# A change to a kernel

A Trainium2 kernel in raw Bass. Each change is traced through the code before it is run; then its result is given, and at the end why.

## The inputs

From the reference program:

~~~python
D_MODEL = 1024
BATCH = 1
SEQ = 256
DEPTH = 1
CTX_LEN = 256
GRID_W = 64
D_MIX = D_MODEL
RW_WIDTH = D_MIX // 2
RW_HEAD = 64
RW_HEADS = RW_WIDTH // RW_HEAD
DECAY_LORA = 64
AAA_LORA = 64
MLA_WIDTH = D_MIX - RW_WIDTH
MLA_HEADS = 8
QK_NOPE = 64
QK_ROPE = 32
QK_DIM = QK_NOPE + QK_ROPE
V_HEAD = MLA_WIDTH // MLA_HEADS
Q_LORA = 384
KV_LORA = 256
AXIS_DIM = QK_ROPE // 2
ROPE_THETA = 10000.0
Q_BLOCK = 128
NORM_EPS = 1e-6
LNX_EPS = 64e-5
ATTN_SCALE = QK_DIM ** -0.5
N_SHIFT = 3 * RW_WIDTH + 2 * DECAY_LORA + 2 * AAA_LORA
MLA_LAT = Q_LORA + KV_LORA + QK_ROPE
D_IN = N_SHIFT + RW_WIDTH + MLA_LAT + MLA_WIDTH
SPLITS = (N_SHIFT, N_SHIFT + RW_WIDTH, N_SHIFT + RW_WIDTH + MLA_LAT)
DEPTH_2 = 2
CHUNK = 64
N_META = 16
N_HEADS = 8
N_KV_HEADS = 2
HEAD_DIM = 128
KV_GROUP = N_HEADS // N_KV_HEADS
ATTN_WIDTH = N_HEADS * HEAD_DIM
IDX_HEADS = 8
IDX_DIM = 64
TOPK_MAX = 256
Q_BLOCK_2 = 64
RNN_WIDTH = D_MODEL
RNN_BLOCKS = 8
RNN_BLOCK_DIM = RNN_WIDTH // RNN_BLOCKS
def setup_inputs(seed=0):
    out = dict(first_inputs(seed))
    for name, value in second_inputs(seed + 1).items():
        if name != "x":
            out[name + "_2"] = value
    return out
def setup_inputs(seed=0):
    import zlib
    import numpy as np
    out = dict(_drawn_inputs(seed))
    spreads = {}
    factors = {'rw_w2': 7.85,
     'rw_a0': 3.393,
     'rw_kk': 3.256,
     'rw_ka': 3.158,
     'rw_lnx_g': 2.97,
     'rw_lnx_b': 4.525,
     'mla_q_norm_g': 8.0,
     'mla_kv_norm_g': 5.397,
     'mix_norm_g_2': 2.793,
     'q_norm_g_2': 8.0,
     'k_norm_g_2': 8.0,
     'rnn_ba_2': 8.0,
     'rnn_bx_2': 8.0,
     'conv_dw_b_2': 4.258,
     'conv_ln_g_2': 6.856,
     'conv_ln_b_2': 6.216,
     'ffn_norm_g_2': 4.344}
    for name, (base, spread) in spreads.items():
        noise = np.random.default_rng([zlib.crc32(name.encode()), seed]).standard_normal(out[name].shape)
        drawn = base * np.exp(spread * noise) if base else spread * noise
        out[name] = jnp.asarray(drawn.astype(out[name].dtype))
    for name, factor in factors.items():
        out[name] = (out[name] * factor).astype(out[name].dtype)
    return out
~~~

## The kernel

This version passes the check below. Parts that the changes do not touch are left out, as marked.

~~~python
from contextlib import ExitStack
import numpy as np
import concourse.bass as bass
from concourse import mybir
F32 = mybir.dt.float32
ALU = mybir.AluOpType
ACT = mybir.ActivationFunctionType
AX_X = mybir.AxisListType.X
P = 128
D = 1024
KD = D // P
TX = 256
T1 = 2 * TX
META = 16
T2 = TX + META
EPS = 1e-6
LNX_EPS = 64e-5
CH = 64
NCH = T1 // CH
MLA_SCALE = 96 ** -0.5
DECAY = float(np.exp(-0.5))
ATT_SCALE = P ** -0.5
IDX_SCALE = 512 ** -0.5
TOPK = 64
BIG = 1e30
TAKEN = -3e38
LAYERS = 2
FT = 22
RING = 4
SLOT = 2048
ARENA = 39168
ADA, WIN, LORA, UQ, UKV, WO1, N1 = 0, 12, 26, 27, 29, 30, 34
(QI_S, KW_S, Q_S, K_S, V_S, XR_S, CV_S, GA_S, YG_S, GT_S, OR_S, OA_S, OC_S, WO_S, FF_S, DN_S, N2) = (
    0, 2, 3, 7, 8, 9, 13, 21, 22, 26, 38, 42, 46, 50, 54, 76, 87)
QI_M, KI_M, WI_M, Q_M, K_M, V_M, XR_M, CV_M, GA_M, YG_M, GT_M, END_M = (
    0, 4, 5, 6, 14, 16, 19, 27, 43, 59, 67, 91)
QT = [(0, META), (META, P), (META + P, P)]
KT = [(0, P), (P, P), (2 * P, T2 - 2 * P)]
CONST0 = [("ident", 128), ("ones", 128)]
CONST1 = [("blk", 128), ("perm32", 32), ("mcos", TX), ("msin", TX), ("mask", 256),
          ("lev", 768), ("restart", T1), ("eye", CH)]
CONST2 = [("perm128", 128), ("perm64", 128), ("cosa", T2), ("sina", T2), ("cosi", T2), ("sini", T2),
          ("adm", 3 * T2)]
PARAM1 = [("norm_g", 8), ("ada_b", 24), ("c", 16), ("mu", 28), ("w0", 8), ("a0", 8), ("kk", 4), ("ka", 4),
          ("rk", 4), ("lnx_g", 4), ("lnx_b", 4), ("q_g", 3), ("kv_g", 2), ("final_g", 8)]
PARAM2 = [("mix_g", 8), ("q_g", 1), ("k_g", 1), ("conv_w", 32), ("conv_b", 8), ("ba", 8), ("bx", 8),
          ("lam", 8), ("dw_w", 248), ("dw_b", 8), ("ln_g", 8), ("ln_b", 8), ("ffn_g", 8)]
def total(spec):
    return sum(n for _, n in spec)
def place(spec, name):
    at = 0
    for known, n in spec:
        if known == name:
            return at, n
        at += n
    raise KeyError(name)
def over(ap, n):
    return ap.unsqueeze(1).broadcast_to((ap.shape[0], n, ap.shape[1]))
def along(ap, n):
    return ap.unsqueeze(2).broadcast_to((ap.shape[0], ap.shape[1], n))
def build(nc, x_h, const0_h, const1_h, const2_h, param1_h, param2_h, meta_h, w1_h, w2_h, out_h):
    with ExitStack() as ctx:
        def sb(name, shape):
            return ctx.enter_context(nc.sbuf_tensor(name, shape, F32))
        def sem(name):
            return ctx.enter_context(nc.semaphore(name))
        PS = ctx.enter_context(nc.psum_tensor("PS", [P, 8, 512], F32))
        ring = sb("ring", [P, RING, SLOT])
        c0 = sb("c0", [P, total(CONST0)])
        cst = sb("cst", [P, max(total(CONST1), total(CONST2))])
        par = sb("par", [P, total(PARAM1)])
        par2 = sb("par2", [P, LAYERS, total(PARAM2)])
        H = sb("H", [P, KD, T2])
        smalls = sb("smalls", [P, 256])
        arena = sb("arena", [P, ARENA])
        def shaped(v, *shape):
            if len(shape) == 1:
                return v
            names = "abcde"[:len(shape)]
            return v.rearrange(f"p ({' '.join(names)}) -> p {' '.join(names)}",
                               **{names[i]: shape[i] for i in range(len(shape))})
        def cut(base, *shape):
            n = int(np.prod(shape))
            assert base + n <= ARENA, (base, n)
            return shaped(arena[:, base:base + n], *shape)
        def small(base, *shape):
            n = int(np.prod(shape))
            assert base + n <= 256, (base, n)
            return shaped(smalls[:, base:base + n], *shape)
        def const(buffer, spec, name, *shape):
            at, n = place(spec, name)
            return shaped(buffer[:, at:at + n], *(shape or (n,)))
        ident, ones = const(c0, CONST0, "ident"), const(c0, CONST0, "ones")
        blk, perm32 = const(cst, CONST1, "blk"), const(cst, CONST1, "perm32")
        mcos, msin = const(cst, CONST1, "mcos"), const(cst, CONST1, "msin")
        mask, lev = const(cst, CONST1, "mask", 2, 128), const(cst, CONST1, "lev", 2, 6, CH)
        restart, eye = const(cst, CONST1, "restart"), const(cst, CONST1, "eye")
        norm_g, ada_b = const(par, PARAM1, "norm_g"), const(par, PARAM1, "ada_b")
        c_in, mu = const(par, PARAM1, "c"), const(par, PARAM1, "mu", 2, 14)
        w0, a0 = const(par, PARAM1, "w0", 2, 4), const(par, PARAM1, "a0", 2, 4)
        kk_g, ka, rk = const(par, PARAM1, "kk"), const(par, PARAM1, "ka"), const(par, PARAM1, "rk")
        lnx_g, lnx_b = const(par, PARAM1, "lnx_g"), const(par, PARAM1, "lnx_b")
        mq_g, mkv_g, final_g = (const(par, PARAM1, n) for n in ("q_g", "kv_g", "final_g"))
        XT = cut(0, KD, T1)
        KK = XT[:, :, 0:TX]
        REST = cut(4096, 11, TX)
        KVL = cut(6912, 3, T1)
        HT = cut(24832, KD, T1)
        ROWS = cut(33024, 24 * P)
        SQ1 = cut(12544, KD, T1)
        USH = cut(16640, 14, T1)
        SH = cut(8448, 14, T1)
        BON = cut(8448 + 12 * T1, 4, TX)
        KDS = cut(15616, 4, TX)
        BKF = cut(16640, 2, 4, NCH, 2, CH)
        ARF = cut(24832, 2, 4, NCH, 2, CH)
        YF = cut(8448, 2, 4, T1)
        DECAYS, GATES = (cut(20736, 4, T1), cut(28928, 4, T1)), (cut(22784, 4, T1), cut(30976, 4, T1))
        TA, TB, TC = (cut(33024 + i * 2048, 4, T1) for i in range(3))
        QM, KM, VM = cut(24832, 8, TX), cut(26880, 8, T1), cut(30976, 4, 512)
        PTM, PM, MT1 = cut(33024, 2, 4, TX), cut(35072, 4, 512), cut(35072, 3, 512)
        LSQ, LSK = cut(28928, 3, TX), cut(29696, 2, T1)
        lent = ring[:, :, :].rearrange("p a b -> p (a b)")
        def lend(i, *shape):
            return shaped(lent[:, 512 * i:512 * i + int(np.prod(shape))], *shape)
        VT, XL = lend(0, NCH, 4, CH), lend(4, 5, 2, 4, CH)
        ZW, AS, P1 = lend(9, 2, 2, 2, 4, CH), lend(13, 2, 4, CH), lend(14, 2, 4, CH)
        RH, BKN = lend(15, 2, 4, CH), cut(33024, 2, 2, 4, 128)
        MKA, MRB, MRK = cut(35072, 2, 2, 4, CH), cut(36096, 2, 2, 4, CH), cut(37120, 2, 2, 4, CH)
        ST, US, SP = cut(38144, 2, 2, 4, CH), cut(6912, 2, 4, CH), cut(7424, 2, 4, CH)
        SC, MOD, G1 = small(0, KD, 2), small(16, 24, 2), small(64, KD, 2)
        C0, KA1, PC, TOT = small(80, 14), small(96, 4), small(100, 2, 4, NCH), small(164, 4, NCH)
        EPSN = small(252, 2)
        MNEG, MSUM, MRS = small(204, 16), small(220, 16), small(236, 16)
        perm128, perm64 = const(cst, CONST2, "perm128"), const(cst, CONST2, "perm64")
        cosa, sina, cosi, sini = (const(cst, CONST2, n) for n in ("cosa", "sina", "cosi", "sini"))
        adm = const(cst, CONST2, "adm", 3, T2)
        q2 = [{n: const(par2[:, l, :], PARAM2, n) for n, _ in PARAM2} for l in range(LAYERS)]
        conv_w = [const(par2[:, l, :], PARAM2, "conv_w", KD, 4) for l in range(LAYERS)]
        dw_w = [const(par2[:, l, :], PARAM2, "dw_w", KD, 31) for l in range(LAYERS)]
        NT = cut(0, KD, T2)
        AT = cut(0, KD, T2)
# ... lines 143 to 147 left out
        XR = cut(7024, KD, T2 + 3)
        YG = cut(9224, KD, T2)
        CVA = cut(11400, KD, T2 + 30)
        CVG = cut(13816, KD, T2)
        GT = cut(15992, 24, T2)
        FA = cut(15992, FT, T2)
        ISC = cut(22520, 2, T2)
        BI = cut(23064, 2, T2)
        SB = cut(23608, 4, T2)
        PT = cut(24696, 3, 8, T2)
        U4, RG, IG = cut(31224, KD, T2), cut(33400, KD, T2), cut(35576, KD, T2)
        TQ = cut(37752, 4, T2)
        SQ2, RS2 = cut(24696, KD, T2), cut(26872, KD, T2)
        RL = cut(29048, 4, T2)
        MG = RG
        MTB = IG
        SG = cut(22520, 2, T2)
        WI, M8 = small(0, 2, 8), small(16, 8)
        NM, SM, RSM = small(24, 4), small(28, 4), small(32, 4)
        CF, NCF, L1, L2, L3, L4 = (small(40 + 8 * i, 8) for i in range(6))
        EPSB = small(96, 1)
        CSQ = cut(11400, KD, T2)
        consts_in, consts1_in, params_in, x_in = (
            sem("consts_in"), sem("consts1_in"), sem("params_in"), sem("x_in"))
# ... lines 172 to 186 left out
        shifted, tanh_ready, lora_made, gates_ready, logs_ready, exps_ready, dir_ready = (
            sem("shifted"), sem("tanh_ready"), sem("lora_made"), sem("gates_ready"),
            sem("logs_ready"), sem("exps_ready"), sem("dir_ready"))
# ... lines 190 to 195 left out
        SCAN_COUNTS = dict(
# ... lines 197 to 200 left out
        SCAN = [dict(zip(SCAN_COUNTS, zeroed[d * len(SCAN_COUNTS):])) for d in range(2)]
        SPENT = 2 * list(SCAN_COUNTS.values())
# ... lines 203 to 206 left out
        def weights(n, *shape):
            return shaped(ring[:, n % RING, 0:int(np.prod(shape))], *shape)
        def slot_wait(pe, n):
            pe.wait_ge(slot_in[n % RING], 16 * (n // RING + 1))
        def halves(h):
            return slice(64 * h, 64 * h + 64)
        def by_chunk(ap):
            return ap.rearrange("p c (n t) -> p (c n) t", t=CH)
        def slots_of(ap, s):
            return ap[:, :, :, s, :].rearrange("p c n t -> p (c n) t")
        def two(ap):
            return ap.rearrange("p c (b t) -> p (c b) t", b=2)
        WIN_TILES = []
# ... lines 220 to 230 left out
        def keep_mla(act, j):
            act.wait_ge(mpt_made, j + 1)
            h, t = divmod(j, 2)
            if h >= 2 and t == 0:
                act.wait_ge(mo_made, h - 1)
            nc.scalar.activation(PTM[:, h % 2, :, P * t:P * t + P],
                                 PS[:, 6 + j % 2, :].rearrange("p (s q) -> p s q", s=4),
                                 ACT.Copy).then_inc(mpt_kept, 1)
        def mla_product(pe, h):
            pe.wait_ge(mpt_kept, 2 * h + 2)
            if h >= 2:
                pe.wait_ge(mo_kept, h - 1)
            for s in range(4):
                last = nc.tensor.matmul(PS[halves(h % 2), h % 2, 0:TX], VM[:, s, 64 * h:64 * h + 64],
                                        PTM[:, h % 2, s, :], start=s == 0, stop=s == 3)
            last.then_inc(mo_made, 1)
        def mla_out(dve, h):
            dve.wait_ge(mo_made, h + 1)
            o = REST[halves(h % 2), 7 + h // 2, :]
            nc.vector.tensor_tensor(o, o, PS[halves(h % 2), h % 2, 0:TX], ALU.mult).then_inc(mo_kept, 1)
        KSQ, RSK = cut(30136, 2, T2), cut(30680, 2, T2)
        consts2_in, params2_in, block1_over = sem("consts2_in"), sem("params2_in"), sem("block1_over")
        out_in = sem("out_in")
        LAYER_COUNTS = dict(
# ... lines 255 to 260 left out
        L = dict(zip(LAYER_COUNTS, zeroed))
        BASE = [{name: l * n + (SPENT[i] if i < len(SPENT) else 0) for i, (name, n) in enumerate(LAYER_COUNTS.items())}
                for l in range(LAYERS)]
        def slot_of(l, n):
            return N1 + l * N2 + n
        def lslot(l, n, *shape):
            return shaped(ring[:, slot_of(l, n) % RING, :], *shape)
        def lslot_wait(pe, l, n):
            pe.wait_ge(slot_in[slot_of(l, n) % RING], 16 * (slot_of(l, n) // RING + 1))
        def first_token(l):
            return META if l == LAYERS - 1 else 0
        def rounds(l):
            return [(t, g) for t in range(3) for g in range(2) if t or l < LAYERS - 1]
        def slot_free(sp, n):
# ... lines 275 to 280 left out
            else:
                l, i = divmod(n - N1, N2)
                B = BASE[l]
# ... lines 284 to 295 left out
        def sync_layers(sp):
            for n in range(N1, N1 + LAYERS * N2):
                slot_free(sp, n - RING)
                sp.dma_start(ring[:, n % RING, :], w2_h[(n - N1) // N2, (n - N1) % N2]).then_inc(slot_in[n % RING], 16)
            for f in range(0, KD, 2):
                sp.wait_ge(L["h_added"], BASE[LAYERS - 1]["h_added"] + f + 2)
                sp.dma_start(out_h[:, f:f + 2, :], H[:, f:f + 2, META:T2]).then_inc(out_in, 16)
            sp.wait_ge(out_in, 16 * KD // 2)
        def tensor_layers(pe, l):
            mm = nc.tensor.matmul
            B, NW = BASE[l], slice(0, T2)
            NQ = slice(first_token(l), T2)
            def sum_tiles(src, bank, n, done):
                for k in range(n):
                    last = mm(PS[:, bank, NQ], ones, src[:, k, NQ], start=k == 0, stop=k == n - 1)
                last.then_inc(done, 1)
            def norm_sums(nth, bank, nw):
                for k in range(KD):
                    pe.wait_ge(L["sq"], B["sq"] + KD * nth + k + 1)
                    last = mm(PS[:, bank, nw], ones, SQ2[:, k, nw], start=k == 0, stop=k == KD - 1)
                last.then_inc(L["sums"], 1)
            def project(n, m, nw):
                lslot_wait(pe, l, n)
                for f in range(2):
                    if m + f >= 4:
                        pe.wait_ge(L["kept"], B["kept"] + m + f - 3)
                    for k in range(KD):
                        if m + f == 0:
                            pe.wait_ge(L["normed"], B["normed"] + k + 1)
                        last = mm(PS[:, (m + f) % 4, nw], lslot(l, n, KD, 256)[:, k, P * f:P * f + P], NT[:, k, nw],
                                  start=k == 0, stop=k == KD - 1)
                    last.then_inc(L["made"], 1)
# ... lines 328 to 359 left out
            pe.wait_ge(L["iroped"], B["iroped"] + 1)
            mm(PS[:, 4, NW], perm64, KIb, start=True, stop=True).then_inc(L["iswap2"], 1)
            pe.wait_ge(L["qk_sq"], B["qk_sq"] + 1)
            pe.wait_ge(L["iroped"], B["iroped"] + 2)
# ... lines 364 to 406 left out
            R = rounds(l)
# ... lines 408 to 495 left out
        def scalar_layers(act, l):
# ... lines 497 to 499 left out
            NQ = slice(Q0, T2)
            def keep(m, out, func, src=None, nw=NQ, **more):
                act.wait_ge(L["made"], B["made"] + m + 1)
                a(out, PS[:, m % 4, nw] if src is None else src, func, **more).then_inc(L["kept"], 1)
            def inverse_root(out, sums, n, done):
                a(out, sums, ACT.Ln, bias=EPSB, scale=1.0 / n)
                nc.scalar.drain()
                a(out, out, ACT.Exp, scale=-0.5).then_inc(done, 1)
# ... lines 508 to 577 left out
            R = rounds(l)
# ... lines 579 to 620 left out
        def vector_layers(dve, l):
# ... lines 622 to 626 left out
            NQ = slice(Q0, T2)
            def norm_model(gain, nth):
                dve.wait_ge(L["root"], B["root"] + nth)
                for k in range(KD):
                    stt(NT[:, k, :], H[:, k, :], gain[:, k:k + 1], RS2[:, 0, :], ALU.mult, ALU.mult
                        ).then_inc(L["normed"], 1)
            def conv_start(c):
                dve.wait_ge(L["kept"], B["kept"] + CV_M + 4 * (c // 2) + 2 + c % 2 + 1)
                tt(CVA[:, c, 30:], CVA[:, c, 30:], CVG[:, c, :], ALU.mult)
                dr()
                ts(CVG[:, c, NQ], CVA[:, c, Q0:T2], dw_w[l][:, c, 0:1], q2l["dw_b"][:, c:c + 1], ALU.mult, ALU.add)
                dr()
            def conv_taps(c, lo, hi):
                for j in range(lo, hi):
                    stt(CVG[:, c, NQ], CVA[:, c, j + Q0:j + T2], dw_w[l][:, c, j:j + 1], CVG[:, c, NQ],
                        ALU.mult, ALU.add)
                    dr()
            def conv_work(lo, hi):
                for n in range(lo, hi):
                    c, j = 2 + n // 31, n % 31
                    if j == 0:
                        conv_start(c)
                    else:
                        conv_taps(c, j, j + 1)
# ... lines 651 to 749 left out
            R = rounds(l)
            each = 156 // len(R)
            for r, (t, g) in enumerate(R):
# ... lines 753 to 759 left out
                dr()
                v.tensor_reduce(NM[0:rows], s, axis=AX_X, op=ALU.max, negate=True).then_inc(L["max"], 1)
                conv_work(each * r, each * r + 4)
                dve.wait_ge(L["exp"], B["exp"] + r + 1)
# ... lines 764 to 770 left out
        def vector_branches(dve, l):
# ... lines 772 to 775 left out
            NQ = slice(first_token(l), T2)
            for i in range(32):
# ... lines 778 to 782 left out
                if i == 9:
                    dve.wait_ge(L["conv_root"], B["conv_root"] + 1)
                    tt(CVG[:, :, NQ], CVG[:, :, NQ], over(TQ[:, 0, NQ], 8), ALU.mult).then_inc(L["conv_normed"], 1)
                dve.wait_ge(L["br_made"], B["br_made"] + i + 1)
                made = PS[:, i % 4, NQ]
# ... lines 788 to 810 left out
        def chunk_at(d, n):
            return n if d == 0 else (3 - n if n < 4 else 11 - n)
        def heads(c):
            return slice(CH * c, CH * c + CH)
        def tensor_scan(pe):
            mm = nc.tensor.matmul
            each = [(q, h) for q in range(4) for h in range(2)]
            def first_products(n, d):
                S, c = SCAN[d], chunk_at(d, n)
                if n:
                    pe.wait_ge(S["p_kept"], 5 * n)
                for q, h in each:
                    last = mm(PS[halves(h), 4 * d, heads(q)], ARF[halves(h), d, q, c, 0, :], BKF[halves(h), d, q, c, h, :],
                              start=True, stop=True)
                last.then_inc(S["a_made"], 1)
# ... lines 826 to 842 left out
            def turn(n, d):
                S, c = SCAN[d], chunk_at(d, n)
                pe.wait_ge(S["b_kept"], n + 1)
                for q in range(4):
                    last = nc.tensor.transpose(PS[:, 4 * d + 2, P * q:P * q + P],
                                               BKF[:, d, q, c, :, :].rearrange("p s t -> p (s t)"), ident)
                last.then_inc(S["t_made"], 1)
            def level(n, l, d):
                S = SCAN[d]
                pe.wait_ge(S["xl_ready"], 5 * n + l)
                pe.wait_ge(S["z_ready"], 6 * n + l)
                for q, h in each:
                    last = mm(PS[halves(h), 4 * d, heads(q)], XL[halves(h), l - 1, d, q, :], ZW[halves(h), n % 2, d, 0, q, :],
                              start=True, stop=True)
                last.then_inc(S["p_made"], 1)
            def widen(n, l, d):
                S = SCAN[d]
                if l == 1:
                    pe.wait_ge(S["b_kept"], n + 1)
                pe.wait_ge(S["p_kept"], 5 * n + l)
                for q, h in each:
                    w, p = ZW[halves(h), n % 2, d, 1, q, :], P1[halves(h), d, q, :]
                    last = mm(PS[halves(h), 4 * d + 1, heads(q)], w, p, start=True, stop=True)
                    if l < 5:
                        last = mm(PS[halves(h), 4 * d + 1, heads(4 + q)], p, w, start=True, stop=True)
                last.then_inc(S["zw_made"], 1)
            def value_part(m, d):
                S, c, par = SCAN[d], chunk_at(d, m), m % 2
                pe.wait_ge(S["b_kept"], m + 1)
                if m:
                    pe.wait_ge(S["s_kept"], m)
                for q, h in each:
                    o = halves(1 - h)
                    last = mm(PS[halves(h), 4 * d + 3, heads(q)], MKA[o, par, d, q, :], VT[o, c, q, :],
                              start=q == 0, stop=m == 0 and q == 3)
                last.then_inc(S["v_made"], 1)
            def state_part(m, d):
                S, c = SCAN[d], chunk_at(d, m)
                pe.wait_ge(S["v_made"], m + 1)
                for q, h in each:
                    last = mm(PS[halves(h), 4 * d + 3, heads(q)], ARF[halves(h), d, q, c, 0, :],
                              ST[halves(h), m % 2, d, q, :], start=False, stop=q == 3)
                last.then_inc(S["rh_made"], 1)
            def solve(m, d):
                S, par = SCAN[d], m % 2
                pe.wait_ge(S["t_kept"], min(m + 2, NCH))
                if m >= 5:
                    pe.wait_ge(S["y_kept"], m - 4)
                pe.wait_ge(S["z_ready"], 6 * m + 6)
                pe.wait_ge(S["rh_kept"], m + 1)
                for q, h in each:
                    last = mm(PS[halves(h), 4 * d + 2, heads(q)], ZW[halves(h), par, d, 0, q, :], RH[halves(h), d, q, :],
                              start=True, stop=True)
                last.then_inc(S["u_made"], 1)
            def state_values(m, d):
                S, c, par = SCAN[d], chunk_at(d, m), m % 2
                pe.wait_ge(S["rh_kept"], m + 1)
                pe.wait_ge(S["t_kept"], m + 1)
                for q, h in each:
                    o = halves(1 - h)
                    last = mm(PS[halves(h), 4 * d + 3, heads(4 + q)], BKN[o, par, d, q, heads(h)], VT[o, c, q, :],
                              start=q == 0, stop=False)
                last.then_inc(S["sv_made"], 1)
            def state_step(m, d):
                S = SCAN[d]
                pe.wait_ge(S["sv_made"], m + 1)
                pe.wait_ge(S["u_kept"], m + 1)
                for q, h in each:
                    last = mm(PS[halves(h), 4 * d + 3, heads(4 + q)], BKN[halves(h), m % 2, d, q, heads(h)],
                              US[halves(h), d, q, :], start=False, stop=q == 3)
                last.then_inc(S["s_made"], 1)
            def output_values(m, d):
                S, c, par = SCAN[d], chunk_at(d, m), m % 2
                pe.wait_ge(S["u_kept"], m + 1)
                for q, h in each:
                    o = halves(1 - h)
                    last = mm(PS[halves(h), 4 * d + 2, heads(4 + q)], VT[o, c, q, :], MRK[o, par, d, q, :],
                              start=q == 0, stop=False)
                last.then_inc(S["yv_made"], 1)
            def output(m, d):
                S, c, par = SCAN[d], chunk_at(d, m), m % 2
                pe.wait_ge(S["yv_made"], m - 3)
                for q, h in each:
                    o = halves(h)
                    out = PS[o, 4 * d + 2, heads(4 + q)]
                    mm(out, ST[o, par, d, q, :], ARF[o, d, q, c, 1, :], start=False, stop=False)
                    last = mm(out, US[o, d, q, :], MRB[o, par, d, q, :], start=False, stop=q == 3)
                last.then_inc(S["y_made"], 1)
# ... lines 931 to 967 left out
        def scalar_scan(act):
            a = nc.scalar.activation
            def q4(bank):
                return bank.rearrange("p (q x) -> p q x", q=4)
            def keep_level(n, l):
                for d in range(2):
                    S = SCAN[d]
                    act.wait_ge(S["p_made"], 5 * n + l)
                    a(P1[:, d], q4(PS[:, 4 * d, 0:256]), ACT.Copy).then_inc(S["p_kept"], 1)
            for n in range(NCH + 1):
                m = n - 1
                if n < NCH:
                    for d in range(2):
                        S = SCAN[d]
                        act.wait_ge(S["a_made"], n + 1)
                        if n:
                            act.wait_ge(S["xl_ready"], 5 * n)
                        a(AS[:, d], q4(PS[:, 4 * d, 0:256]), ACT.Copy).then_inc(S["a_kept"], 1)
                if m >= 0:
                    for d in range(2):
                        S = SCAN[d]
                        act.wait_ge(S["rh_made"] if m else S["v_made"], m if m else 1)
                        a(RH[:, d], q4(PS[:, 4 * d + 3, 0:256]), ACT.Copy).then_inc(S["rh_kept"], 1)
                if n < NCH:
                    keep_level(n, 1)
                    for d in range(2):
                        S = SCAN[d]
# ... lines 995 to 998 left out
                if m >= 0:
                    for d in range(2):
                        S = SCAN[d]
# ... lines 1002 to 1012 left out
                        a(YF[:, d, :, heads(c)], q4(PS[:, 4 * d + 2, 256:512]), ACT.Copy).then_inc(S["y_kept"], 1)
        def pool_scan(pool):
            tt = nc.gpsimd.tensor_tensor
            for n in range(NCH):
                m = n - 1
                for l in range(1, 6):
                    for d in range(2):
                        S = SCAN[d]
                        if l == 1:
                            pool.wait_ge(S["a_kept"], n + 1)
                        if n:
                            pool.wait_ge(S["p_made"], 5 * (n - 1) + l)
                        tt(XL[:, l - 1, d], AS[:, d], over(lev[:, d, l, :], 4), ALU.mult).then_inc(S["xl_ready"], 1)
                    if l == 1 and 1 <= m < NCH - 1:
                        for d in range(2):
                            S, c = SCAN[d], chunk_at(d, m)
                            pool.wait_ge(S["s_kept"], m)
                            tt(SP[:, d], ST[:, m % 2, d], along(PC[:, d, :, c], CH), ALU.mult).then_inc(S["sp_ready"], 1)
        def vector_scan(dve):
            v = nc.vector
            tt, dr = v.tensor_tensor, v.drain
            def q4(bank):
                return bank.rearrange("p (q x) -> p q x", q=4)
            def part(bank, n, s):
                return q4(bank[:, 0:512 if n >= 4 else 256])[:, :, CH * s:CH * s + CH]
            def widened(n, l, d):
                S = SCAN[d]
                dve.wait_ge(S["zw_made"], 5 * n + l)
                k = 2 if l < 5 else 1
                zw = ZW[:, n % 2, d, 0:k].rearrange("p k q t -> p (k q t)")
                tt(zw, zw, PS[:, 4 * d + 1, 0:256 * k], ALU.add).then_inc(S["z_ready"], 1)
            def state(m, d):
                S, c = SCAN[d], chunk_at(d, m)
                dve.wait_ge(S["s_made"], m + 1)
                if 1 <= m:
                    dve.wait_ge(S["sp_ready"], m)
                for q in range(4):
                    made, end, to = PS[:, 4 * d + 3, heads(4 + q)], PC[:, d, q, c:c + 1], ST[:, (m + 1) % 2, d, q, :]
                    if m:
                        last = v.scalar_tensor_tensor(to, made, end, SP[:, d, q, :], ALU.mult, ALU.add)
                    else:
                        last = v.tensor_scalar(to, made, end, None, ALU.mult)
                last.then_inc(S["s_kept"], 1)
            for n in range(NCH + 1):
                m = n - 1
                if n < NCH:
                    for d in range(2):
                        S = SCAN[d]
                        dve.wait_ge(S["b_made"], n + 1)
                        if n >= 2:
                            dve.wait_ge(S["u_made"], n - 1)
                        tt(ZW[:, n % 2, d, 0], part(PS[:, 4 * d + 1, :], n, 0), over(lev[:, 1 - d, 0, :], 4), ALU.mult)
                        dve.wait_ge(S["a_kept"], n + 1)
                        tt(ZW[:, n % 2, d, 1], AS[:, d], over(lev[:, d, 0, :], 4), ALU.mult)
                        dr()
                        zw = ZW[:, n % 2, d].rearrange("p k q t -> p (k q) t")
                        tt(zw, zw, over(eye, 8), ALU.add).then_inc(S["z_ready"], 1)
                    for d in range(2):
                        S = SCAN[d]
                        if n >= 2:
                            dve.wait_ge(S["v_made"], n - 1)
                        last = tt(MKA[:, n % 2, d], part(PS[:, 4 * d + 2, :], n, 0), over(mask[:, d, 0:CH], 4), ALU.mult)
                        if n >= 4:
                            if n >= 6:
                                dve.wait_ge(S["y_made"], n - 5)
                            tt(MRK[:, n % 2, d], part(PS[:, 4 * d + 2, :], n, 1), over(mask[:, d, CH:P], 4), ALU.mult)
                            last = tt(MRB[:, n % 2, d], part(PS[:, 4 * d + 1, :], n, 1), over(mask[:, d, CH:P], 4),
                                      ALU.mult)
                        last.then_inc(S["b_kept"], 1)
# ... lines 1082 to 1089 left out
        def _(sp):
            sp.dma_start(par[:, 0:total(PARAM1)], param1_h).then_inc(params_in, 16)
            sp.dma_start(c0[:, :], const0_h).then_inc(consts_in, 16)
            for n in range(N1):
                if n >= RING:
                    slot_free(sp, n - RING)
                if n == WO1:
                    sp.wait_ge(steps_over, 4)
                sp.dma_start(ring[:, n % RING, :], w1_h[n]).then_inc(slot_in[n % RING], 16)
                if n == 1:
                    sp.dma_start(XT, x_h).then_inc(x_in, 16)
                if n == RING - 1:
                    sp.dma_start(cst[:, 0:total(CONST1)], const1_h).then_inc(consts1_in, 16)
                    sp.dma_start(H[:, :, 0:META], meta_h).then_inc(consts2_in, 16)
                    for l in range(LAYERS):
                        sp.dma_start(par2[:, l, :], param2_h[l]).then_inc(params2_in, 16)
            sp.wait_ge(pn_var, 1)
            sp.dma_start(cst[:, 0:total(CONST2)], const2_h).then_inc(consts2_in, 16)
            sync_layers(sp)
        @block.tensor
        def _(pe):
            mm = nc.tensor.matmul
            pe.wait_ge(consts_in, 16)
            def low_rank(d, tile, bank):
                for c in range(4):
                    last = mm(PS[:, bank + c, :],
                              weights(LORA, SLOT)[halves(d), 512 * (tile - 12) + P * c:512 * (tile - 12) + P * c + P],
                              SH[halves(d), tile, :], start=True, stop=True)
                last.then_inc(lora_made, 1)
            pe.wait_ge(c_silu, 1)
            for n in range(ADA, WIN + 1):
# ... lines 1121 to 1128 left out
                if n >= 1:
                    pe.wait_ge(tile_kept, n)
                    for m in (2 * n - 2, 2 * n - 1):
                        last = nc.tensor.transpose(PS[:, 5, 2 * m:2 * m + 2], ROWS[0:2, P * m:P * m + P],
                                                   ident[0:2, 0:2])
                if n == 5:
                    pe.wait_ge(sq_ready, 1)
# ... lines 1136 to 1140 left out
            for n in range(WIN, LORA):
                i = m - WIN
                if i == 16:
                    pe.wait_ge(consts1_in, 16)
                    pe.wait_ge(kk_sq, 1)
                    for c in range(4):
# ... lines 1147 to 1190 left out
            for i in range(4):
                last = mm(PS[64:96, 4 + i, :], perm32[64:96, :],
                          QM[64:96, 2 * i:2 * i + 2, :].rearrange("p h t -> p (h t)"), start=True, stop=True)
            last.then_inc(swap_made, 1)
            slot_wait(pe, UKV)
# ... lines 1196 to 1211 left out
            for i in range(19):
                if i < 16:
# ... lines 1214 to 1216 left out
                    mm(PS[:, 2 + i % 4, :], QM[0:96, h, P * t:P * t + P], KM[0:96, h, :],
                       start=True, stop=True).then_inc(ms_made, 1)
                if i >= 3:
                    j = i - 3
# ... lines 1221 to 1224 left out
                    for s in range(4):
                        last = nc.tensor.transpose(PS[:, 6 + j % 2, P * s:P * s + P],
                                                   PM[:, j % 4, P * s:P * s + P], ident)
                    last.then_inc(mpt_made, 1)
                    if t == 1 and h >= 1:
                        mla_product(pe, h - 1)
            mla_product(pe, 7)
            pe.wait_ge(mo_kept, 8)
            low_rank(1, 12, 4)
            low_rank(1, 13, 0)
            pe.drain().then_inc(low_used, 1)
            pe.wait_ge(gates_ready, 3)
            for n in range(NCH):
                for c in range(4):
                    for h in range(2):
                        last = mm(PS[halves(1 - h), n // 2, 256 * (n % 2) + CH * c:256 * (n % 2) + CH * c + CH],
                                  SH[halves(h), 8 + c, CH * n:CH * n + CH], eye[halves(h)], start=True, stop=True)
                if n % 2:
                    last.then_inc(vt_made, 1)
            pe.wait_ge(vt_kept, NCH // 2)
            pe.wait_ge(steps_ready, 1)
            tensor_scan(pe)
            pe.sem_inc(steps_over, 1)
            pe.wait_ge(steps_over, 4)
            pe.wait_ge(bon_in, 1)
            for c in range(4):
                last = mm(PS[:, c, 0:TX], blk, KDS[:, c, :], start=True, stop=True)
            last.then_inc(bon_sums, 1)
            pe.wait_ge(pn_in, 1)
            for c in range(4):
                last = mm(PS[:, 4 + c, 0:TX], blk, YF[:, 0, c, TX:T1], start=True, stop=True)
            last.then_inc(pn_mean, 1)
            pe.wait_ge(pn_sq, 1)
            for c in range(4):
                last = mm(PS[:, 4 + c, 0:TX], blk, YF[:, 1, c, TX:T1], start=True, stop=True)
            last.then_inc(pn_var, 1)
            def wo_part(i, ks):
                for k in ks:
                    rhs = REST[:, k, :] if k < 4 else REST[:, 7 + k - 4, :]
                    last = mm(PS[:, i % 4, 0:TX], weights(WO1 + i // 2, KD, 256)[:, k, P * (i % 2):P * (i % 2) + P],
                              rhs, start=k == 4, stop=k == 3)
                return last
# ... lines 1267 to 1285 left out
        def _(act):
            a = nc.scalar.activation
            def inverse_root(out, sums, n, e, done):
                a(out, sums, ACT.Ln, bias=EPSN[:, e:e + 1], scale=1.0 / n)
                nc.scalar.drain()
                last = a(out, out, ACT.Exp, scale=-0.5)
                if done is not None:
                    last.then_inc(done, 1)
# ... lines 1294 to 1304 left out
            for i, (rows, width, dst, func) in enumerate(WIN_TILES):
# ... lines 1306 to 1309 left out
                if i == 15:
                    act.wait_ge(shifted, 1)
                    a(SH[:, 12, :], SH[:, 12, :], ACT.Tanh).then_inc(tanh_ready, 1)
                if i == 17:
                    act.wait_ge(kk_var, 1)
# ... lines 1315 to 1377 left out
            act.wait_ge(pn_var, 1)
            inverse_root(TA[:, :, 0:TX], PS[:, 4:8, 0:TX], CH, 1, pn_root)
            for k in range(KD):
                act.wait_ge(x1_kept, k + 1)
                a(SQ1[:, k, 0:TX], XT[:, k, TX:T1], ACT.Square).then_inc(fn_sq, 1)
            act.wait_ge(fn_sums, 1)
            inverse_root(TB[:, 0, 0:TX], PS[:, 4, 0:TX], D, 0, fn_root)
            for l in range(LAYERS):
                scalar_layers(act, l)
        @block.gpsimd
        def _(pool):
            g = nc.gpsimd
            pool.wait_ge(dir_ready, 1)
            for d in range(2):
                if d == 1:
                    pool.wait_ge(logs_ready, 1)
                pool.wait_ge(gates_ready, 2 + d)
                for h in range(2):
                    o = halves(h)
                    g.tensor_tensor(slots_of(BKF[o, d], h).rearrange("p (b n) t -> p b n t", n=4),
                                    KK[o].rearrange("p b (n t) -> p b n t", t=CH),
                                    two(GATES[d])[o].rearrange("p b (n t) -> p b n t", t=CH), ALU.mult)
                    g.drain()
                if d == 0:
                    for c in range(4):
                        g.tensor_scalar(GATES[0][:, c, :], GATES[0][:, c, :], ka[:, c:c + 1], KA1[:, c:c + 1],
                                        ALU.mult, ALU.add)
                    g.drain()
                    g.tensor_tensor(GATES[0], GATES[0], SH[:, 4:8, :], ALU.mult)
                    g.drain()
                    g.tensor_copy(KDS, GATES[0][:, :, TX:T1])
                    g.drain()
                    for h in range(2):
                        o = halves(h)
                        g.tensor_copy(slots_of(BKF[o, 0], 1 - h), by_chunk(GATES[0][o]))
                        g.drain()
                g.drain().then_inc(pool_keys, 1)
            pool.wait_ge(keys_ready, 1)
            g.tensor_tensor(KDS, KDS, TC[:, :, TX:T1], ALU.add)
            g.drain()
            g.tensor_tensor(KDS, KDS, SH[:, 0:4, TX:T1], ALU.mult)
            g.drain()
            g.tensor_tensor(KDS, KDS, along(rk, TX), ALU.mult)
            g.drain().then_inc(bon_in, 1)
            pool.wait_ge(steps_ready, 1)
            pool_scan(pool)
            pool.drain().then_inc(steps_over, 1)
        @block.vector
        def _(dve):
# ... lines 1427 to 1436 left out
            dve.wait_ge(root_ready, 1)
            tt(SQ1, XT, over(rs, KD), ALU.mult)
            dve.wait_ge(mod_made, 1)
            tt(MOD, PS[:, 5, 0:48].rearrange("p (m c) -> p m c", c=2), along(ada_b, 2), ALU.add)
# ... lines 1441 to 1450 left out
            def decay_sums(d):
                for c in range(4):
                    v.tensor_tensor_scan((TC, TB)[d][:, c, :], restart, DECAYS[d][:, c, :], 0.0, ALU.mult, ALU.add)
            tt(C0, mu[:, 0, :], mu[:, 1, :], ALU.add)
            dr()
# ... lines 1456 to 1523 left out
            for d in range(2):
# ... lines 1525 to 1539 left out
                if d == 1:
                    dve.wait_ge(gates_ready, 4)
                    tt(TC, TC, SH[:, 4:8, :], ALU.mult).then_inc(keys_ready, 1)
                    dr()
                    for h in range(2):
# ... lines 1545 to 1553 left out
                for c in range(4):
                    av = ARF[:, d, c, :, 0, :].rearrange("p (b n) t -> p b n t", b=2)
                    kv = KK[:, 2 * c:2 * c + 2, :].rearrange("p b (n t) -> p b n t", t=CH)
                    for b in range(2):
                        stt(av[:, b], av[:, b], -1.0, kv[:, b], ALU.mult, ALU.mult)
# ... lines 1559 to 1569 left out
            dve.wait_ge(bon_sums, 1)
            tt(BON, PS[:, 0:4, 0:TX], SH[:, 8:12, TX:T1], ALU.mult)
            dve.wait_ge(pn_mean, 1)
            stt(y, PS[:, 4:8, 0:TX], -1.0 / CH, y, ALU.mult, ALU.add)
            dr()
            tt(sq, y, y, ALU.mult).then_inc(pn_sq, 1)
# ... lines 1576 to 1590 left out
            for k in range(KD):
                last = stt(H[:, k, META:T2], XT[:, k, TX:T1], final_g[:, k:k + 1], TB[:, 0, 0:TX],
                           ALU.mult, ALU.mult)
            last.then_inc(block1_over, 1)
            for l in range(LAYERS):
                vector_layers(dve, l)
def layout_constants():
    i = np.arange(P)
    r64 = i % 64
    def swap(width):
        m = np.zeros((P, P), np.float32)
        half = width // 2
        for o in range(P):
            first = o % width < half
            m[o + half if first else o - half, o] = -1.0 if first else 1.0
        return m
    t = {"ident": np.eye(P), "ones": np.ones((P, P))}
    t["blk"] = i[:, None] // 64 == i[None] // 64
    t["perm32"] = np.zeros((P, 32))
    t["perm32"][64:96] = swap(16)[0:32, 0:32]
    theta = np.float32(10000.0)
    inv = theta ** (-np.arange(0, 16, 2, dtype=np.float32) / 16)
    pos = np.arange(TX)
    d = i % 32
    where = np.where((d // 16 == 0)[:, None], (pos // 64)[None], (pos % 64)[None]).astype(np.float32)
    ang = where * inv[d % 8][:, None]
    t["mcos"], t["msin"] = np.cos(ang), np.sin(ang)
    s, x = r64[:, None], np.arange(64)[None]
    t["mask"] = np.concatenate([s < x, s <= x, s > x, s >= x], 1)
    lev = [(s // (2 * m) == x // (2 * m)) & (s // m != x // m) for m in (1, 2, 4, 8, 16, 32)]
    t["lev"] = np.concatenate([half & level for half in (s > x, s < x) for level in lev], 1)
    t["eye"] = s == x
    t["restart"] = np.tile(np.arange(T1) % CH != 0, (P, 1))
    t["perm128"], t["perm64"] = swap(128), swap(64)
    pos = np.arange(T2, dtype=np.float32)
    for n, dim in (("a", 128), ("i", 64)):
        inv = theta ** (-np.arange(0, dim, 2, dtype=np.float32) / dim)
        ang = pos[None] * inv[i % (dim // 2)][:, None]
        t["cos" + n], t["sin" + n] = np.cos(ang), np.sin(ang)
    chunk = lambda p: np.where(p < META, 0, 1 + (p - META) // 64)
    keys = np.arange(T2)
    t["adm"] = np.concatenate([np.where(chunk(keys)[None] <= chunk(first + i)[:, None], 0.0, -BIG)
                               for first, _ in QT], 1)
    return [np.concatenate([np.asarray(t[n], np.float32) for n, _ in spec], 1)
            for spec in (CONST0, CONST1, CONST2)]
def columns(a):
    a = np.asarray(a)
    return a.reshape(-1, P).T
def slots(w):
    return w.reshape(KD, P, -1, 256).transpose(2, 1, 0, 3).reshape(-1, P, SLOT)
def padded(a):
    out = np.zeros((P, SLOT), a.dtype)
    out[:, :a.shape[1]] = a
    return out[None]
def layout_first(v):
# ... lines 1646 to 1651 left out
    w = v["w_in"][0]
    win = np.concatenate([w[:, :2976], np.zeros((D, 96), w.dtype), w[:, 2976:]], 1)
    lora = np.concatenate([v["rw_w2"][0].reshape(P, 512), v["rw_a2"][0].reshape(P, 512)], 1)
    uq = v["mla_w_uq"][0].reshape(3, P, 2, 384).transpose(2, 1, 0, 3).reshape(2, P, 1152)
    ukv = v["mla_w_ukv"][0].reshape(2, P, 1024).transpose(1, 0, 2).reshape(P, 2048)
    stream = np.concatenate([slots(v["ada_w"][0]), slots(win), padded(lora), padded(uq[0]), padded(uq[1]),
                             padded(ukv), slots(v["w_out"][0])])
    assert stream.shape[0] == N1
    return np.concatenate([par[n] for n, _ in PARAM1], 1), stream
def layout_layer(v, l):
    g = lambda n: v[n + "_2"][l]
# ... lines 1663 to 1671 left out
    q, k, vv, qi, ki, wi, xr, yg, cv, gt = (w[:, a:b] for a, b in zip(at[:-1], at[1:]))
    kiwi = np.concatenate([ki, wi, np.zeros((D, 184), w.dtype)], 1)
    paired = lambda a, b: np.stack([slots(a), slots(b)], 1).reshape(-1, P, SLOT)
    gates = np.stack([g("rnn_wa"), g("rnn_wx")], 0).transpose(2, 0, 1, 3).reshape(1, P, SLOT)
    down = g("w_ffn_down").reshape(11, 2, P, D).transpose(0, 2, 1, 3).reshape(11, P, SLOT)
    stream = np.concatenate([slots(qi), slots(kiwi), slots(q), slots(k), slots(vv), slots(xr),
                             paired(cv[:, :D], cv[:, D:]), gates, slots(yg), slots(gt), slots(g("w_o_rnn")),
                             slots(g("w_o_attn")), slots(g("w_o_conv")), slots(g("w_out")),
                             paired(g("w_ffn_gate"), g("w_ffn_up")), down])
    assert stream.shape[0] == N2
    return np.concatenate([par[n] for n, _ in PARAM2], 1), stream
def kernel(**inputs):
    import concourse.bacc as bacc
# ... lines 1685 to 1698 left out
    args = [nc.dram_tensor(n, a.shape, mybir.dt.from_np(a.dtype), kind="ExternalInput").ap()
            for n, a in arrays.items()]
    args.append(nc.dram_tensor("out_dram", (P, KD, TX), F32, kind="ExternalOutput").ap())
# ... lines 1702 to 1706 left out
~~~

## The check

Each version is built for the chip and then run in the instruction-level simulator with its race detector on. The run must end, and the outputs must be finite and agree with the reference within bounds. A version can fail by a data race, a semaphore race, a deadlock, NaN or inf, wrong values, a read of memory that it has not written, or a refusal by the build. The simulator fills memory that was never written with NaN and refuses most reads of bytes that still belong to an earlier tile.

## Change 1, to the kernel above

~~~diff
--- before.py
+++ after.py
@@ -38,7 +38,7 @@
 KT = [(0, P), (P, P), (2 * P, T2 - 2 * P)]
 CONST0 = [("ident", 128), ("ones", 128)]
 CONST1 = [("blk", 128), ("perm32", 32), ("mcos", TX), ("msin", TX), ("mask", 256),
-          ("lev", 768), ("restart", T1), ("eye", CH)]
+          ("lev", 384), ("restart", T1)]
 CONST2 = [("perm128", 128), ("perm64", 128), ("cosa", T2), ("sina", T2), ("cosi", T2), ("sini", T2),
           ("adm", 3 * T2)]
 PARAM1 = [("norm_g", 8), ("ada_b", 24), ("c", 16), ("mu", 28), ("w0", 8), ("a0", 8), ("kk", 4), ("ka", 4),
@@ -91,10 +91,14 @@
             at, n = place(spec, name)
             return shaped(buffer[:, at:at + n], *(shape or (n,)))
         ident, ones = const(c0, CONST0, "ident"), const(c0, CONST0, "ones")
+        def level_mask(d, l):
+            i = 6 * d + l
+            return H[:, i // 4, META + CH * (i % 4):META + CH * (i % 4) + CH]
+        eye = H[:, 3, META:META + CH]
         blk, perm32 = const(cst, CONST1, "blk"), const(cst, CONST1, "perm32")
         mcos, msin = const(cst, CONST1, "mcos"), const(cst, CONST1, "msin")
-        mask, lev = const(cst, CONST1, "mask", 2, 128), const(cst, CONST1, "lev", 2, 6, CH)
-        restart, eye = const(cst, CONST1, "restart"), const(cst, CONST1, "eye")
+        mask, lev = const(cst, CONST1, "mask", 2, 128), const(cst, CONST1, "lev", 6, CH)
+        restart = const(cst, CONST1, "restart")
         norm_g, ada_b = const(par, PARAM1, "norm_g"), const(par, PARAM1, "ada_b")
         c_in, mu = const(par, PARAM1, "c"), const(par, PARAM1, "mu", 2, 14)
         w0, a0 = const(par, PARAM1, "w0", 2, 4), const(par, PARAM1, "a0", 2, 4)
@@ -1022,7 +1026,7 @@
                             pool.wait_ge(S["a_kept"], n + 1)
                         if n:
                             pool.wait_ge(S["p_made"], 5 * (n - 1) + l)
-                        tt(XL[:, l - 1, d], AS[:, d], over(lev[:, d, l, :], 4), ALU.mult).then_inc(S["xl_ready"], 1)
+                        tt(XL[:, l - 1, d], AS[:, d], over(level_mask(d, l), 4), ALU.mult).then_inc(S["xl_ready"], 1)
                     if l == 1 and 1 <= m < NCH - 1:
                         for d in range(2):
                             S, c = SCAN[d], chunk_at(d, m)
@@ -1061,9 +1065,9 @@
                         dve.wait_ge(S["b_made"], n + 1)
                         if n >= 2:
                             dve.wait_ge(S["u_made"], n - 1)
-                        tt(ZW[:, n % 2, d, 0], part(PS[:, 4 * d + 1, :], n, 0), over(lev[:, 1 - d, 0, :], 4), ALU.mult)
+                        tt(ZW[:, n % 2, d, 0], part(PS[:, 4 * d + 1, :], n, 0), over(level_mask(1 - d, 0), 4), ALU.mult)
                         dve.wait_ge(S["a_kept"], n + 1)
-                        tt(ZW[:, n % 2, d, 1], AS[:, d], over(lev[:, d, 0, :], 4), ALU.mult)
+                        tt(ZW[:, n % 2, d, 1], AS[:, d], over(level_mask(d, 0), 4), ALU.mult)
                         dr()
                         zw = ZW[:, n % 2, d].rearrange("p k q t -> p (k q) t")
                         tt(zw, zw, over(eye, 8), ALU.add).then_inc(S["z_ready"], 1)
@@ -1238,7 +1242,7 @@
                 for c in range(4):
                     for h in range(2):
                         last = mm(PS[halves(1 - h), n // 2, 256 * (n % 2) + CH * c:256 * (n % 2) + CH * c + CH],
-                                  SH[halves(h), 8 + c, CH * n:CH * n + CH], eye[halves(h)], start=True, stop=True)
+                                  SH[halves(h), 8 + c, CH * n:CH * n + CH], ident[halves(h), halves(h)], start=True, stop=True)
                 if n % 2:
                     last.then_inc(vt_made, 1)
             pe.wait_ge(vt_kept, NCH // 2)
@@ -1387,6 +1391,13 @@
         @block.gpsimd
         def _(pool):
             g = nc.gpsimd
+            pool.wait_ge(consts1_in, 16)
+            for d in range(2):
+                for l in range(6):
+                    g.tensor_tensor(level_mask(d, l), lev[:, l, :], mask[:, 1 - d, 0:CH], ALU.mult)
+            pool.wait_ge(consts_in, 16)
+            g.tensor_tensor(eye, ident[:, 0:CH], ident[:, CH:P], ALU.add)
+            g.drain()
             pool.wait_ge(dir_ready, 1)
             for d in range(2):
                 if d == 1:
@@ -1617,9 +1628,7 @@
     t["mcos"], t["msin"] = np.cos(ang), np.sin(ang)
     s, x = r64[:, None], np.arange(64)[None]
     t["mask"] = np.concatenate([s < x, s <= x, s > x, s >= x], 1)
-    lev = [(s // (2 * m) == x // (2 * m)) & (s // m != x // m) for m in (1, 2, 4, 8, 16, 32)]
-    t["lev"] = np.concatenate([half & level for half in (s > x, s < x) for level in lev], 1)
-    t["eye"] = s == x
+    t["lev"] = np.concatenate([(s // (2 * m) == x // (2 * m)) & (s // m != x // m) for m in (1, 2, 4, 8, 16, 32)], 1)
     t["restart"] = np.tile(np.arange(T1) % CH != 0, (P, 1))
     t["perm128"], t["perm64"] = swap(128), swap(64)
     pos = np.arange(T2, dtype=np.float32)
~~~

### Trace

1. The diff, hunk by hunk.
- `CONST1` loses `eye`, and `lev` goes from 768 to 384 columns. This changes the layout of `cst`.
- `level_mask(d, l)` now names a 64-column piece of `H`, and `eye` names `H[:, 3, 16:80]`. `lev` becomes shape (6, 64).
- `pool_scan` multiplies by `level_mask(d, l)`.
- `vector_scan` uses `level_mask(1 - d, 0)`, `level_mask(d, 0)` and the new `eye`.
- The tensor block's V turning reads `ident[halves(h), halves(h)]` in place of `eye[halves(h)]`, into PSUM banks 0 to 3.
- The gpsimd block starts with waits on `consts1_in` and `consts_in`, twelve products, one sum and a drain.
- `layout_constants` builds the undirected `lev` and no `eye`.

2. `cst` layout. CONST1 is now 128+32+256+256+256+384+512 = 1824 columns: `mask` at 672, `lev` at 928, `restart` at 1312. CONST2 is 256+4·272+816 = 2160. The buffer takes the maximum, 2160, against 2272 before, so space shrinks. The load `cst[:, 0:total(CONST1)]` is 1824 wide, and the host array is concatenated over the same spec: `t["lev"]` holds six [128, 64] pieces, which is 384. No printed consumer of `t["eye"]` remains, since the return iterates the specs. The widths agree.

3. Addresses in `H`. For d=0, l=0, i=0 gives `H[:, 0, 16:80]`. For d=0, l=5, i=5 gives `H[:, 1, 80:144]`. For d=1, l=5, i=11 gives `H[:, 2, 208:272]`, which ends exactly at T2. `eye` is in k=3, so it meets no mask. All thirteen pieces are disjoint.

4. Values of the masks. The old `lev` for d=0 was `s > x` & level. The new product is `lev[:, l, :] * mask[:, 1 - d, 0:CH]`. `mask` is laid out as (2, 128): row 0 is [s<x, s<=x] and row 1 is [s>x, s>=x]. With d=0 it takes row 1's first half, s>x. With d=1 it takes row 0's, s<x. Is the direction swapped anywhere? `lev[:, 1 - d, 0, :]` became `level_mask(1 - d, 0)` and `lev[:, d, l, :]` became `level_mask(d, l)`, with indices kept. The products are of 0 and 1 and exact.

5. Value of `eye`. `ident[:, 0:64] + ident[:, 64:128]` has a 1 at column p for p<64 and at column p−64 above, which is `s == x` with s = p % 64. Same table as before.

6. The matmul operand. For h=0, `ident[0:64, 0:64]` is an identity of 64; for h=1, `ident[64:128, 64:128]` is one too. Both start on the same partition as `SH[halves(h), ...]`, both are fp32 in SBUF, and the output stays at `halves(1 - h)`. `pe.wait_ge(consts_in, 16)` stands at the head of the tensor block, so `c0` has landed. A slice `[0:64, 64:128]` would have been zero, but that is not what is written.

7. Inputs of the Pool prologue. `consts1_in` receives one printed increment of 16, from the sync engine at `n == RING - 1`, before any `slot_free`. The Trainium skill's DMA page says that only the full 16 means all data landed, and 16 is what the wait asks. `consts_in` likewise gets one 16. Neither DMA depends on Pool, so no cycle forms. `mask` and `lev` are both within the 1824 columns, so nothing unwritten is read. No operand is in PSUM, which this engine cannot access.

8. Pool to Pool. The twelve products write separate bytes and read only constants. `g.drain()` follows the sum, before later work. `pool_scan` reads `level_mask` full-partition, and the elementwise split gives each core its own 16 partitions, so the producer and reader of a partition are the same core. Long before those reads there are several further drains and waits on other engines.

9. Pool to Vector: does any semaphore order the first read of `level_mask(1 - d, 0)`? No new semaphore was added. The read for n=0, d=0 follows `dve.wait_ge(S["b_made"], 1)`. The tensor engine makes its first scan products from `BKF` after `pe.wait_ge(steps_ready, 1)`. Pool writes `slots_of(BKF[o, 0], 1 - h)` and signals `g.drain().then_inc(pool_keys, 1)`, after the mask writes. The line that waits on `pool_keys` is left out (vector lines 1525 to 1539). Yet the scan reads those `BKF` bytes under `steps_ready`, and the race detector accepted the earlier version, so `steps_ready` must sit behind `pool_keys`. Pool's prologue drain is earlier in the same stream than that increment. The chain masks, `pool_keys`, `steps_ready`, `b_made`, Vector read is therefore whole, and it covers `eye` as well.

10. Who else touches these bytes of `H` in block 1? The meta DMA writes `H[:, :, 0:META]`, columns 0 to 15, and the masks start at column 16. The printed Vector write is `stt(H[:, k, META:T2], ...)` at the end. Unprinted lines of the vector block could use `H`, which cannot be settled; all scratch names printed live in `arena`, `ring` or `smalls`.

11. Could that final write overtake mask reads? Pool ends with `pool.drain().then_inc(steps_over, 1)` after `pool_scan`. The tensor engine waits `steps_over` ≥ 4 before `bon_sums`, `pn_mean`, `pn_var` and the rest; Vector waits on `bon_sums` before it proceeds to the end. Pool's last mask read (n=7, l=5, d=1) is thus finished. Vector's own mask reads come earlier in its queue, and a drain, `dr()`, stands between them and the final write. Each k row, columns 16 to 271, is rewritten whole, so no mask value survives into block 2.

12. Could the CONST2 load overwrite `lev` or `mask` under the prologue's reads? It follows `sp.wait_ge(pn_var, 1)`, which comes after `steps_over` 4, hence after Pool's drain. `ident` is never reloaded in the printed code.

13. Broadcast shapes. `over(level_mask(d, l), 4)` turns [128, 64] into [128, 4, 64] with step 0, as the old slice did; `over(eye, 8)` gives [128, 8, 64]. The 272-column row pitch of `H` does not enter a two-dimensional slice at fixed k. `XL[:, l - 1, d]` keeps its shape.

14. Weighing. Values, layout and sizes agree, and the new waits can be met. The riskiest access is Vector's first read of masks written by Pool; it is closed by `g.drain().then_inc(pool_keys, 1)` feeding `steps_ready` and then `dve.wait_ge(S["b_made"], n + 1)`. What stays open is an unseen use of `H`, `lev` or `eye` in omitted lines. The forecast is that the version passes.

Verdict before the run: it passes the check (chance of passing: 90 in 100).

### Result

The version passed the check. It also gave the right result on a Trainium2 chip.

## Why change 1 passed

A near version failed with a data race:

~~~text
RaceCondition: Single-core race (core 0)
READ(H) without proper synchronization with prior op WRITE(H) which is Pool instruction #18, but this READ is only synchronized with Pool instructions through #4.
Prior Instruction I-10195 :  PL TensorTensor wait:S[consts_in]>=16 out=[dt.float32@H_set+832:[[2176, 128], [1, 64]]] in=[dt.float32@c0_set:[[256, 128], [1, 64]], dt.float32@c0_set+64:[[256, 128], [1, 64]]] op=AluOpType.add 
[cut]
~~~

From that version to this one:

~~~diff
--- before.py
+++ after.py
@@ -1243,5 +1243,5 @@
                     for h in range(2):
                         last = mm(PS[halves(1 - h), n // 2, 256 * (n % 2) + CH * c:256 * (n % 2) + CH * c + CH],
-                                  SH[halves(h), 8 + c, CH * n:CH * n + CH], eye[halves(h)], start=True, stop=True)
+                                  SH[halves(h), 8 + c, CH * n:CH * n + CH], ident[halves(h), halves(h)], start=True, stop=True)
                 if n % 2:
                     last.then_inc(vt_made, 1)
~~~

The most exposed place is the tensor block's turning of V. In this change `eye` is no longer loaded by DMA; Pool writes it with `g.tensor_tensor(eye, ident[:, 0:CH], ident[:, CH:P], ALU.add)`. The near version still passed `eye[halves(h)]` to that matmul. Its message names the write as the Pool add at `H_set+832`, which is 3·272+16, the start of `eye`, and says the read was synchronized with Pool only through #4 while the write is #18. The reader is cut off in the message, but it is the turning matmul: that operand is the only difference between the two versions, and with it replaced the race is gone. The printed wait just before it, `pe.wait_ge(gates_ready, 3)`, did not order it after Pool's add.

Here the operand is `ident[halves(h), halves(h)]`, the same 64-wide identity, loaded by DMA and covered by `pe.wait_ge(consts_in, 16)`. In the printed code the tensor engine no longer reads the pieces of `H` that Pool writes.

The remaining Vector reads come later, after `dve.wait_ge(S["b_made"], n + 1)`, behind `pe.wait_ge(steps_ready, 1)` and, likely, `pool_keys`, which Pool raises on a drain after its prologue. The rule, from the message and the skill's account of engines that synchronize only through semaphores, is that a read needs a semaphore path from its writer when that writer is another engine. The near version on a chip: not run.

The trace in hindsight. Step 9 decides the order for Vector, and step 6 shows the matmul operand is right and loaded under `consts_in`. Step 6 checks only value, partitions and load; it does not say that reading Pool's `eye` at that point would lack an order, which is what the near run shows. Step 9 rests on left-out lines: that `steps_ready` "must sit behind `pool_keys`" is inferred from the earlier version being accepted. The pass supports that order, and settles step 10's doubt about an unseen clashing use of `H` for the simulator run; the separate chip run gave the right result.

To carry over. When a constant loaded by DMA becomes one that another engine computes, list every reader by engine and find for each reader on an engine other than the writer's a semaphore path from the new writer; the earliest reader may have had only the DMA's wait.
